# A change to a kernel

A Trainium2 kernel in raw Bass. Each change is traced through the code before it is run; then its result is given, and at the end why.

## The inputs

From the reference program:

~~~python
D_MODEL = 1024
BATCH = 1
SEQ = 256
DEPTH = 2
DEC_BATCH = 1
DEC_SEQ = 256
PAST_LEN = 128
GRID_W = 64
Q_BLOCK = 128
HEAD_DIM = 64
EPS = 1e-6
A_HEADS = 8
A_KV_HEADS = 2
A_GROUP = A_HEADS // A_KV_HEADS
A_WIDTH = A_HEADS * HEAD_DIM
A_KV_WIDTH = A_KV_HEADS * HEAD_DIM
ROT_FREQS = HEAD_DIM // 4
ROPE_THETA = 10000.0
B_HEADS = 4
B_V_DIM = 2 * HEAD_DIM
B_QK_WIDTH = B_HEADS * 2 * HEAD_DIM
B_WIDTH = B_HEADS * B_V_DIM
N_BRANCHES = 2
IN_COLS = A_WIDTH + 2 * A_KV_WIDTH + 2 * B_QK_WIDTH + B_WIDTH + N_BRANCHES * D_MODEL
REL_BUCKETS = 32
REL_MAX_DIST = 128
N_EXPERTS = 16
N_GROUPS = 4
EXPERTS_PER_GROUP = N_EXPERTS // N_GROUPS
TOP_K = 2
D_FF_EXPERT = 512
kernel_name = 'hybrid_gqa_diffattn_grouped_moe_encoder'
_drawn_inputs = setup_inputs
def setup_inputs(seed: int = 0) -> dict:
    key = jax.random.key(seed)
    ks = jax.random.split(key, 32)
    f32 = jnp.float32
    def nrm(k, shape, scale):
        return jax.random.normal(k, shape, f32) * scale
    return {
        'x_prompt': nrm(ks[0], (BATCH, SEQ, D_MODEL), 1.0),
        'x_sample': nrm(ks[1], (DEC_BATCH, DEC_SEQ, D_MODEL), 1.0),
        'c_prompt': nrm(ks[2], (BATCH, D_MODEL), 1.0),
        'c_sample': nrm(ks[3], (DEC_BATCH, D_MODEL), 1.0),
        'w_ada': nrm(ks[4], (DEPTH, D_MODEL, 6 * D_MODEL), 0.5 * D_MODEL ** -0.5),
        'b_ada': nrm(ks[5], (DEPTH, 6 * D_MODEL), 0.02),
        'norm_attn': 1.0 + nrm(ks[6], (DEPTH, D_MODEL), 0.02),
        'norm_ffn': 1.0 + nrm(ks[7], (DEPTH, D_MODEL), 0.02),
        'w_in': nrm(ks[8], (DEPTH, D_MODEL, IN_COLS), D_MODEL ** -0.5),
        'q_norm_a': 1.0 + nrm(ks[9], (DEPTH, HEAD_DIM), 0.02),
        'k_norm_a': 1.0 + nrm(ks[10], (DEPTH, HEAD_DIM), 0.02),
        'lambda_q1': nrm(ks[11], (DEPTH, HEAD_DIM), 0.1),
        'lambda_k1': nrm(ks[12], (DEPTH, HEAD_DIM), 0.1),
        'lambda_q2': nrm(ks[13], (DEPTH, HEAD_DIM), 0.1),
        'lambda_k2': nrm(ks[14], (DEPTH, HEAD_DIM), 0.1),
        'subln_b': 1.0 + nrm(ks[15], (DEPTH, B_V_DIM), 0.02),
        'rel_bias': nrm(ks[16], (REL_BUCKETS, B_HEADS), 0.5),
        'w_branch_a': nrm(ks[17], (DEPTH, A_WIDTH, D_MODEL), A_WIDTH ** -0.5),
        'w_branch_b': nrm(ks[18], (DEPTH, B_WIDTH, D_MODEL), B_WIDTH ** -0.5),
        'w_out': nrm(ks[19], (DEPTH, D_MODEL, D_MODEL), D_MODEL ** -0.5),
        'w_router': nrm(ks[20], (D_MODEL, N_EXPERTS), D_MODEL ** -0.5),
        'router_bias': nrm(ks[21], (N_EXPERTS,), 0.01),
        'w_gate': nrm(ks[22], (DEPTH, N_EXPERTS, D_MODEL, D_FF_EXPERT), D_MODEL ** -0.5),
        'w_up': nrm(ks[23], (DEPTH, N_EXPERTS, D_MODEL, D_FF_EXPERT), D_MODEL ** -0.5),
        'w_down': nrm(ks[24], (DEPTH, N_EXPERTS, D_FF_EXPERT, D_MODEL), D_FF_EXPERT ** -0.5),
        'final_norm': 1.0 + nrm(ks[25], (D_MODEL,), 0.02),
    }
def setup_inputs(seed=0):
    import zlib
    import numpy as np
    out = dict(_drawn_inputs(seed))
    spreads = {}
    factors = {'norm_attn': 3.598,
     'q_norm_a': 8.0,
     'k_norm_a': 5.418,
     'lambda_q1': 3.363,
     'lambda_k1': 3.605,
     'lambda_q2': 3.302,
     'lambda_k2': 3.561,
     'subln_b': 3.761,
     'final_norm': 2.797}
    for name, (base, spread) in spreads.items():
        noise = np.random.default_rng([zlib.crc32(name.encode()), seed]).standard_normal(out[name].shape)
        drawn = base * np.exp(spread * noise) if base else spread * noise
        out[name] = __import__('jax').numpy.asarray(drawn.astype(out[name].dtype))
    for name, factor in factors.items():
        out[name] = (out[name] * factor).astype(out[name].dtype)
    return out
~~~

## The kernel

This version passes the check below. Parts that the changes do not touch are left out, as marked.

~~~python
import math
from contextlib import ExitStack
import numpy as np
import concourse.bass as bass
from concourse import mybir
F32 = mybir.dt.float32
F32R = mybir.dt.float32r
I32 = mybir.dt.int32
ALU = mybir.AluOpType
ACT = mybir.ActivationFunctionType
AX = mybir.AxisListType.X
P = 128
D = 1024
KC = D // P
SEQ = 256
GROUPS = 2
TOK = SEQ * GROUPS
TT = TOK // P
DEPTH = 2
HD = 64
A_HEADS = 8
A_GROUP = 4
B_HEADS = 4
GRID_W = 64
EPS = 1e-6
SCALE = HD ** -0.5
NE = 16
NG = 4
EPG = NE // NG
FF = 512
FC = FF // P
MODS = 6
MC = MODS * KC
MAX_TILES = 2 * TOK // P + NE
TILE_ROWS = MAX_TILES * P
BUCKETS = 32
BIG = 1e30
CONST_COLS = {}
# ... lines 39 to 44 left out
CONST_W = _at
KEPT_W = CONST_COLS["bucket"][0]
RING = 6
ADA = MC * P // 512
ADA_FIRST = 2 * KC // 4
SLOT = {"ada0": 1, "ada1": 2, "ada2": 0, "ada3": 3, "qa": 1, "kva": 2, "qb": 0, "kb": 3, "vb": 1}
SLOT.update({f"ada{i}": (2, 0, 3, 1)[(i - ADA_FIRST) % 4] for i in range(ADA_FIRST, ADA)})
SLOT.update({"ga0": 2, "gb0": 0, "bra": 3, "brb": 1, "ga1": 2, "gb1": 0, "wo0": 2, "wo1": 0})
BLOCKS = list(SLOT)
TURN = {b: sum(1 for a in BLOCKS[:i] if SLOT[a] == SLOT[b]) for i, b in enumerate(BLOCKS)}
SLOT_BLOCKS = [sum(1 for b in BLOCKS if SLOT[b] == s) for s in range(RING)]
PARTS = {"qa": 8, "bra": 2}
W_IN = {"qa": (0, 512), "kva": (512, 256), "qb": (768, 512), "kb": (1280, 512), "vb": (1792, 512),
        "ga0": (2304, 512), "ga1": (2816, 512), "gb0": (3328, 512), "gb1": (3840, 512)}
EXPERT_SLOTS = ((1, 2, 0), (3, 4, 5))
PARTS_BEFORE = 16
LAST_PARTS = ((12, 8, 4), (6, 2, 0))
W_GROUPS = [("qa", c) for c in range(4)] + [("kva", 0), ("kva", 1)] + [("qb", c) for c in range(4)] + \
# ... lines 63 to 65 left out
OUT_GROUPS = len(W_GROUPS) - KC
W_BUFS = 4
QKV_GROUPS = 18
def group_no(block, c):
    return W_GROUPS.index((block, c))
def group_key(n):
    block, c = W_GROUPS[n]
    if block == "vb":
        return "vb3"
    if block == "kva":
        return ("ka", "va")[c]
    if block[:2] == "wo":
        return "out", int(block[2]) * 4 + c
    if block[0] == "g":
        return block[:2], int(block[2]) * 4 + c
    return f"{block}{c}"
PAR = {"norm_attn": 0, "norm_ffn": KC, "subln": 2 * KC, "q_norm": 2 * KC + 1, "k_norm": 2 * KC + 2,
       "neg_lam": 2 * KC + 3, "b_ada": 2 * KC + 4}
PAR_W = 2 * KC + 4 + MC
def lam_init(layer):
    return 0.8 - 0.6 * math.exp(-0.3 * layer)
def constants():
    c = np.zeros((P, CONST_W), np.float32)
    def put(name, value):
        at, n = CONST_COLS[name]
        c[: value.shape[0], at:at + n] = value
# ... lines 92 to 123 left out
A_UNITS = [("A", c, half, g) for g in range(GROUPS) for c in range(A_GROUP) for half in range(2)]
B_UNITS = [("B", h, 0, g) for g in range(GROUPS) for h in range(B_HEADS)]
UNITS = A_UNITS + B_UNITS
N_UNITS = len(UNITS)
LAG = {"scores": 0, "turn": 2, "values": 3, "subln": 4}
ATT_STEPS = N_UNITS + LAG["subln"]
ADA_STEP = {2 + 2 * n: ADA_FIRST + n for n in range(ADA - ADA_FIRST)}
QKV_ORDER = ["qa0", "qa1", "qa2", "qa3", "ka", "va", "qb0", "turn_va", "rope0", "qb1", "rope1", "qb2", "rope2",
             "qb3", "rope3", "kb0", "rope4", "kb1", "kb2", "kb3", "vb0", "vb1", "vb2", "vb3"]
GROUP_AFTER = {group_key(n - W_BUFS): n for n in range(W_BUFS, QKV_GROUPS)}
GROUP_STEP = {ATT_STEPS - W_BUFS + n: QKV_GROUPS + n for n in range(W_BUFS)}
def attention_steps():
    for i in range(ATT_STEPS):
        for stage, back in LAG.items():
            u = i - back
            if 0 <= u < N_UNITS and not (stage == "subln" and UNITS[u][0] == "A"):
                yield i, stage, u
        if i in ADA_STEP:
            yield i, "ada_rows", ADA_STEP[i]
        if i - 1 in ADA_STEP:
            yield i, "ada_cols", ADA_STEP[i - 1]
def merge_steps():
    for half in range(2):
        for gate, y in (("ga", "ya"), ("gb", "yb")):
            for j in range(4 * half, 4 * half + 4):
                yield gate, y, j
MERGE_AHEAD = 1
BRANCH_STEP = 21
def merge_order():
    n = len(list(merge_steps()))
    for i in range(n + MERGE_AHEAD):
        if i < n:
            yield "gate", i
        if i >= MERGE_AHEAD:
            yield "branch", i - MERGE_AHEAD
# ... lines 159 to 172 left out
def psum_uses(keys):
    turn, count, out = {}, [0] * 8, {}
    for key, ring in keys:
        k = turn.get(ring, 0)
        turn[ring] = k + 1
        bank = ring[k % len(ring)]
        out[key] = (bank, count[bank])
        count[bank] += 1
    return out, count
def setup_uses():
    yield "rows0", (0, 1)
    yield "rows1", (0, 1)
def back_uses():
    for c in range(KC):
        yield ("back", c), (c,)
# ... lines 188 to 228 left out
def final_uses():
    yield from back_uses()
    yield ("sumsq", 0), (0,)
    for half in range(2):
        for t in range(TT):
            yield ("y", t, half), ((4, 5), (6, 7))[half]
SHIFT_ACT = (0, 2, 4, 5, 7)
SCALE_DVE = (0, 4)
def build_trunk(nc, t_in, y_prompt, y_sample):
# ... lines 238 to 243 left out
    with ctx:
        def sb(name, shape, dt=F32):
            return ctx.enter_context(nc.sbuf_tensor(name, shape, dt))
        def sem(name):
            return ctx.enter_context(nc.semaphore(name))
        h2_dram = nc.dram_tensor("rows_by_token", (TOK, D), F32, kind="Internal").ap()
        y_dram = nc.dram_tensor("y_by_choice", (2 * TOK, D), F32, kind="Internal").ap()
        rel_dram = nc.dram_tensor("bias_by_distance", (P, B_HEADS, 512), F32, kind="Internal").ap()
        with ExitStack() as under:
            ring = [under.enter_context(nc.sbuf_tensor(f"ring{s}", [P, 4096], F32)) for s in range(RING)]
            hT = under.enter_context(nc.sbuf_tensor("hT", [P, KC, TOK], F32))
# ... lines 255 to 262 left out
        with ExitStack() as under:
            zone = under.enter_context(nc.sbuf_tensor("zone", [P, 13 * 1024], F32))
# ... lines 265 to 267 left out
        def part(at, n):
            return z[:, at:at + n]
        def part_r(at, n):
            return zr[:, at:at + n]
        w_low = [w[:, :] for w in w_lo] + [w_hi[:, :, :, :].rearrange("p b k n -> p (b k n)"),
                                           x_hi[:, :, :].rearrange("p c t -> p (c t)")]
# ... lines 274 to 307 left out
        with ExitStack() as under:
            tmp = under.enter_context(nc.sbuf_tensor("tmp", [P, 2, TOK], F32))
        br_hi = sb("br_hi", [P, 2, 4, P], F32R)
        root = sb("root", [P, 2, TOK])
        squares = root[:, :, SEQ:TOK]
        silu = tmp
        act_rows = root[:, 0, :]
        rstd = sb("rstd", [P, TOK])
        params = sb("params", [P, DEPTH, PAR_W])
        cur = sb("cur", [P, PAR_W])
        fin = sb("fin", [P, KC])
        cg = sb("cg", [P, GROUPS, KC])
        cs = sb("cs", [P, KC, 32])
        mod = sb("mod", [P, MC, GROUPS])
        mul1 = sb("mul1", [P, 2, KC, GROUPS])
        w_rout = sb("w_rout", [P, KC, NE])
        rb = sb("rb", [P, NE])
        lam_s = sb("lam_s", [P, 3, 2, DEPTH])
        eps = sb("eps", [P, 1])
        nmax = sb("nmax", [P, 3, 2, 2])
        psums = sb("psums", [P, 3, 2, 2])
        inv = sb("inv", [P, 3, 2, 2])
        sc = part(10240, 64).rearrange("p (t e) -> p t e", t=TT)
        biased = part(10304, 64).rearrange("p (t e) -> p t e", t=TT)
        small = part(10368, 160).rearrange("p (i e) -> p i e", i=10)
        wide = part(10528, 320).rearrange("p (i t e) -> p i t e", i=5, t=TT)
        pick = part(10848, 128).rearrange("p (i t e) -> p i t e", i=2, t=TT)
        logits = zone[0:NE, 12288:12288 + TOK]
        gw = sb("gw", [P, 2, TT])
        slots = sb("slots", [P, 2, TT])
        slot_place = sb("slot_place", [P, 2, 2 * TT])
        reached = part(9216, 200).rearrange("p (m i) -> p m i", m=2 * TT)
        in_tile = part(9416, 192).rearrange("p (m i) -> p m i", m=2 * TT)
        at_place = part(8192, 1024).rearrange("p (m r) -> p m r", m=2 * TT)
        row_f = part(9608, 3 * MAX_TILES).rearrange("p (w i) -> p w i", w=3)
        row_i = sb("row_i", [P, 2, MAX_TILES], I32)
        row_now = sb("row_now", [P, 2, 2], I32)
        four = sb("four", [P, 4, TT])
# ... lines 346 to 352 left out
        bank = [ctx.enter_context(nc.psum_tensor(f"bank{b}", [P, 512], F32)) for b in range(8)]
        def K(name, rows=P):
            at, n = CONST_COLS[name]
            return const[0:rows, at:at + n]
        names = ["mod_ready", "ada_rows", "x_hi_ready", "x_lo_ready", "w_hi_ready", "w_lo_ready",
                 "vaT_ready", "sq_ready", "sumsq_ready", "xn_ready", "h_ready_a", "h_ready_v", "qkb_ready",
# ... lines 359 to 363 left out
        S = {n: sem(n) for n in names}
# ... lines 365 to 382 left out
        part_hi_ready = sem("part_hi_ready")
        part_lo_ready = sem("part_lo_ready")
        part_used = sem("part_used")
        aT_done = sem("aT_done")
        aT_hi_ready = sem("aT_hi_ready")
# ... lines 388 to 416 left out
            def __init__(self, eng, handle):
                self.eng, self.handle, self.n = eng, handle, 0
            def step(self, ins):
                ins.then_inc(self.handle, 1)
                self.n += 1
            def last(self):
                self.eng.wait_ge(self.handle, self.n)
        def wait_full(eng, use, key):
            b, n = use[key]
            eng.wait_ge(full[b], n + 1)
            return bank[b]
        def freed(ins, use, key):
            ins.then_inc(free[use[key][0]], 1)
        def pairs_of(eng):
            eng.wait_ge(S["plan_ready"], 1)
            before = eng.value_load(plan_i[0:1, 0:1], min_val=0, max_val=(DEPTH - 1) * MAX_TILES // 2)
            rest = eng.value_load(plan_i[0:1, 2:3], min_val=NE // 2 - 1, max_val=MAX_TILES // 2 - 1)
            return before, rest
        def wait_landed(eng, layer, b):
            s = SLOT[b]
            all_parts = sum(PARTS.get(x, 1) for x in BLOCKS if SLOT[x] == s)
            parts = sum(PARTS.get(x, 1) for x in BLOCKS if SLOT[x] == s and TURN[x] <= TURN[b])
            eng.wait_ge(landed[s], layer * (16 * all_parts) + 16 * parts)
        def group_view(slot, b, c):
            n = W_IN[b][1] if b in W_IN else 512
            return slot[:, 0:KC * n].rearrange("p (k n) -> p k n", k=KC)[:, :, c * P:(c + 1) * P]
        def wait_h(eng, c):
            if c in SHIFT_ACT:
                eng.wait_ge(S["h_ready_a"], KC - len(SCALE_DVE) + SHIFT_ACT.index(c) + 1)
            else:
                eng.wait_ge(S["h_ready_v"], [k for k in range(KC) if k not in SHIFT_ACT].index(c) + 1)
        @block.sync
        def _(sp):
            def load(layer, b):
# ... lines 451 to 459 left out
                elif b == "bra":
                    dst = dst.rearrange("p (k n) -> p k n", k=A_GROUP)
                    for half in range(2):
                        src = t_in["w_branch_a"][layer:layer + 1, half * 256:(half + 1) * 256, :]\
                            .rearrange("o (k p) n -> p (o k) n", p=HD)
                        sp.dma_start(dst[half * HD:(half + 1) * HD], src).then_inc(landed[SLOT[b]], 16)
                    return
                elif b == "brb":
                    src = t_in["w_branch_b"][layer:layer + 1, :, :].rearrange("o (k p) n -> p (o k) n", p=P)
# ... lines 469 to 474 left out
                if b == "qa":
                    dst = dst.rearrange("p k (c two d) -> p k c two d", two=2, d=HD)
                    src = src.rearrange("p k (two c d) -> p k two c d", two=2, d=HD)
                    for c in range(A_GROUP):
                        for half in range(2):
                            sp.dma_start(dst[:, :, c, half, :], src[:, :, half, c, :]).then_inc(landed[SLOT[b]], 16)
                    return
                sp.dma_start(dst, src).then_inc(landed[SLOT[b]], 16)
            def load_rows_back(pairs, layer):
                for par in range(2):
                    sp.wait_ge(y_stored[par], pairs * 16 + 16)
                nc.sync.sem_inc(sp_passed, 1)
                for t in range(TT):
                    sp.dma_start(got_both[:, :, t, :],
                                 y_dram.rearrange("(j t p) d -> p j t d", j=2, p=P)[:, :, t, :])\
                      .then_inc(got_rows[t], 16)
            for t in range(TT):
                x_in = t_in[("x_prompt", "x_sample")[t // 2]]
                sp.dma_start(got[0][:, t, :], x_in[0, (t % 2) * P:(t % 2 + 1) * P, :]).then_inc(in_x[t], 16)
            for layer in range(DEPTH):
                sp.wait_ge(planned, layer + 1)
                nc.sync.sem_inc(sp_passed, 1)
                before = sp.value_load(plan_i[0:1, 1:2], min_val=0, max_val=DEPTH * MAX_TILES // 2)
                for b in BLOCKS:
                    if not TURN[b]:
                        par = 0 if SLOT[b] in EXPERT_SLOTS[0] else 1
                        left = LAST_PARTS[par][EXPERT_SLOTS[par].index(SLOT[b])]
                        sp.wait_ge(part_used, before * 12 + PARTS_BEFORE - left)
                        nc.sync.sem_inc(sp_passed, 1)
                    if b == "qa" and layer:
                        load_rows_back(before, layer)
                    if TURN[b]:
                        sp.wait_ge(used[SLOT[b]], layer * SLOT_BLOCKS[SLOT[b]] + TURN[b])
                    load(layer, b)
                for k, (name, s) in enumerate(zip(("w_gate", "w_up", "w_down"), EXPERT_SLOTS[0])):
                    sp.wait_ge(used[s], layer * SLOT_BLOCKS[s] + SLOT_BLOCKS[s])
                    sp.dma_start(ring[s][:, :].rearrange("p (k n) -> p k n", k=(KC, KC, FC)[k]),
                                 t_in[name][layer:layer + 1, 0, :, :].rearrange("o (k p) n -> p (o k) n", p=P))\
                      .then_inc(w_landed[0][k], 16)
                sp.wait_ge(planned, layer + 2)
                nc.sync.sem_inc(sp_passed, 1)
                done_before = sp.value_load(plan_i[0:1, 0:1], min_val=0, max_val=(DEPTH - 1) * MAX_TILES // 2)
                rest = sp.value_load(plan_i[0:1, 2:3], min_val=NE // 2 - 1, max_val=MAX_TILES // 2 - 1)
                def expert_of(tile):
                    return sp.value_load(plan_i[0:1, bass.ds(tile + 4, 1)], min_val=0, max_val=NE - 1)
                def load_weights(k, e, par):
                    name = ("w_gate", "w_up", "w_down")[k]
                    sp.dma_start(ring[EXPERT_SLOTS[par][k]][:, :].rearrange("p (k n) -> p k n", k=(KC, KC, FC)[k]),
                                 t_in[name][layer:layer + 1, bass.ds(e, 1), :, :]
                                 .rearrange("o e (k p) n -> p (o e k) n", p=P))\
                      .then_inc(w_landed[par][k], 16)
                e1 = expert_of(1)
                for k in range(3):
                    load_weights(k, e1, 1)
                def expert(p, par):
                    at = (done_before + p) * 12 + 2 + 6 * par
                    e = expert_of(p * 2 + par + 2)
                    for k, after in enumerate((0, 2, 6)):
                        sp.wait_ge(part_used, PARTS_BEFORE + at + after)
                        load_weights(k, e, par)
                with sp.Fori(0, rest) as p:
                    for par in range(2):
                        expert(p, par)
            sp.wait_ge(planned, DEPTH + 1)
            pairs = sp.value_load(plan_i[0:1, 1:2], min_val=0, max_val=DEPTH * MAX_TILES // 2)
            load_rows_back(pairs, DEPTH)
            for t in range(TT):
                sp.wait_ge(y_rows_a, t + 1)
                sp.wait_ge(y_rows_v, t + 1)
                out = (y_prompt, y_sample)[t // 2]
                sp.dma_start(out[0, (t % 2) * P:(t % 2 + 1) * P, :], y_tok[:, t, :]).then_inc(stored, 16)
            sp.wait_ge(stored, 16 * TT)
        @block.tensor
        def _(pe):
            mm = nc.tensor.matmul
            def take(use, key):
                b, n = use[key]
                if n:
                    pe.wait_ge(free[b], n)
                return bank[b]
            def done(use, key, ins):
                ins.then_inc(full[use[key][0]], 1)
            def mm3(out, hi, lo, x_first, x_second, start, stop):
                mm(out, lo, x_first, start=start, stop=False)
                mm(out, hi, x_second, start=False, stop=False)
                return mm(out, hi, x_first, start=False, stop=stop)
            def in_group(key, n, first=False, before=0):
                b, c = W_GROUPS[n]
                ps = take(layer_use, key)
                pe.wait_ge(S["w_lo_ready"], n + 1)
                low = group_view(w_lo[SLOT[b]], b, c)
                for k in range(KC):
                    if first:
                        pe.wait_ge(S["x_lo_ready"], before + k + 1)
                    ins = mm3(ps[:, :], w_hi[:, n % W_BUFS, k, :], low[:, k, :], x_hi[:, k, :], x_lo[:, k, :],
                              k == 0, k == KC - 1)
                done(layer_use, key, ins)
            def sumsq(use, key, count):
                ps = take(use, key)
                pe.wait_ge(S["sumsq_ready"], count)
                done(use, key, mm(ps[:, :], K("ones"), tmp[:, 0, :], start=True, stop=True))
            def ada_rows(layer, i):
                b = f"ada{i}"
                ps = take(layer_use, ("ada_rows", i))
                wait_landed(pe, layer, b)
                w = ring[SLOT[b]][:, :].rearrange("p (k n) -> p k n", k=KC)
                for k in range(KC):
                    j = k % 4
                    ins = mm(ps[32 * j:32 * (j + 1), :], cs[:, k, :], w[:, k, :], start=(k < 4), stop=(k >= KC - 4))
                done(layer_use, ("ada_rows", i), ins)
                nc.tensor.drain().then_inc(used[SLOT[b]], 1)
            def ada_cols(i):
                ps = take(layer_use, ("ada_cols", i))
                pe.wait_ge(S["ada_rows"], i + 1)
                for q in range(4):
                    ins = nc.tensor.transpose(ps[:, q * P:(q + 1) * P], tmp[:, i % 2, q * P:(q + 1) * P], K("ident"))
                done(layer_use, ("ada_cols", i), ins)
            nc.tensor.sem_inc(part_used, PARTS_BEFORE)
            pe.wait_ge(in_const, 16)
            pe.wait_ge(in_rows, 16 * 7)
# ... lines 595 to 598 left out
            def bias_by_distance():
                pe.wait_ge(set_bias, 1)
                for h in range(B_HEADS):
                    ps = take(layer_use, ("bias", h))
                    done(layer_use, ("bias", h), mm(ps[:, :], relb_wide[0:BUCKETS, h, :], bucket[0:BUCKETS, :],
                                                    start=True, stop=True))
            def rms_wide():
                ps = take(layer_use, ("sumsq", 0))
                pe.wait_ge(x_diag_ready, TT)
                for t in range(TT):
                    ins = mm(ps[:, t * P:(t + 1) * P], K("ones"), x_diag[:, t, :], start=True, stop=True)
                done(layer_use, ("sumsq", 0), ins)
# ... lines 611 to 623 left out
            def back_squares(use, nth):
                ps = take(use, ("sumsq", 0))
                for c in range(KC):
                    pe.wait_ge(S["sq_ready"], 2 * KC * nth + c + 1)
                    ins = mm(ps[:, :], K("ones"), hT[:, c, :], start=(c == 0), stop=(c == KC - 1))
                done(use, ("sumsq", 0), ins)
            for layer in range(DEPTH):
# ... lines 631 to 786 left out
                def turn_rows(n, par, nth):
                    pe.wait_ge(xg_landed[par], nth * 16)
                    for c in range(KC):
                        ins = nc.tensor.transpose(bank[4 + c // 4][:, (c % 4) * P:(c % 4 + 1) * P],
                                                  xg[:, par, c * P:(c + 1) * P], K("ident"))
                    ins.then_inc(xgT_done, 1)
                def turn_act(n):
                    pe.wait_ge(a_ready, n + 2)
                    for f in range(FC):
                        ins = nc.tensor.transpose(bank[6][:, f * P:(f + 1) * P], act_rows[:, f * P:(f + 1) * P], K("ident"))
                    ins.then_inc(aT_done, 1)
                def gate_or_up(k_, par, q, at):
                    wv = w_low[EXPERT_SLOTS[par][k_]].rearrange("p (k n) -> p k n", k=KC)
                    hi = part_hi[q[0]].rearrange("p (k n) -> p k n", k=KC // 2)
                    h = q[1]
                    pe.wait_ge(part_lo_ready, at + 1)
                    out = bank[k_][:, :]
                    for k in range(KC // 2):
                        c = h * (KC // 2) + k
                        mm(out, xg_hi[:, par, c, :], wv[:, c, :], start=(c == 0), stop=False)
                        mm(out, xg_lo[:, par, c, :], hi[:, k, :], start=False, stop=False)
                        ins = mm(out, xg_hi[:, par, c, :], hi[:, k, :], start=False, stop=(c == KC - 1))
                    ins.then_inc(part_used, 1)
                def down(par, q, at):
                    wv = w_low[EXPERT_SLOTS[par][2]].rearrange("p (k n) -> p k n", k=FC)
                    hi = part_hi[q[0]].rearrange("p (k n) -> p k n", k=FC // 2)
                    pe.wait_ge(part_lo_ready, at + 1)
                    for k in range(FC // 2):
                        f = q[1] * (FC // 2) + k
                        for half in range(2):
# ... lines 817 to 820 left out
                            ins = mm(out, aT_hi[:, f, :], hi[:, k, cols], start=False, stop=(f == FC - 1))
                    ins.then_inc(part_used, 1)
                def gate(n, par, h, at):
                    if h == 0:
                        pe.wait_ge(xg_hi_ready, n + 1)
                        pe.wait_ge(xg_lo_ready, n + 1)
                        pe.wait_ge(silu_ready, n + 1)
                    gate_or_up(0, par, (at[0], h), at[1])
                def expert(p, par, last=False):
                    n = (before + p) * 2 + par
                    ends_here = last and par == 1
                    first = 2 + 6 * par
                    at = (before + p) * 12 + first
                    buf = [(first + i) % 4 for i in range(6)]
                    if not ends_here:
                        turn_rows(n + 1, 1 - par, before + p + 1 + par)
                    pe.wait_ge(a_ready, n + 1)
                    gate_or_up(1, par, (buf[0], 0), at)
                    gate_or_up(1, par, (buf[1], 1), at + 1)
                    if not ends_here:
                        gate(n + 1, 1 - par, 0, (buf[2], at + 2))
                    turn_act(n)
                    if not ends_here:
                        gate(n + 1, 1 - par, 1, (buf[3], at + 3))
                    d = 2 if ends_here else 4
                    pe.wait_ge(aT_hi_ready, n + 1)
                    pe.wait_ge(aT_lo_ready, n + 1)
                    pe.wait_ge(y_ready, n + 1)
                    down(par, (buf[d], 0), at + d)
                    down(par, (buf[d + 1], 1), at + d + 1)
# ... lines 851 to 869 left out
        def _(act):
# ... lines 871 to 893 left out
            act.wait_ge(zeroed, 1)
            af(cs[:, :, 0:GROUPS].rearrange("p k g -> p g k"), cg[:, :, :], ACT.Silu).then_inc(set_act, 1)
            act.wait_ge(set_dve, 1)
            af(lam_s[:, 1, :, :], lam_s[:, 0, :, :], ACT.Exp).then_inc(set_act, 1)
            for t in range(TT):
                act.wait_ge(in_x[t], 16)
                af(x_square, got[0][:, t, :], ACT.Square, accum_out=x_rms[:, 0, t:t + 1]).then_inc(x_mean, 1)
                act.wait_ge(x_mean, t + 1)
            af(x_rms[:, 1, :], x_rms[:, 0, :], ACT.Sqrt, bias=eps[:, 0:1], scale=1.0 / D).then_inc(x_mean, 1)
            act.wait_ge(x_rstd, 1)
            act.wait_ge(in_const, 16)
            for t in range(TT):
                af(x_diag[:, t, :], K("ident"), ACT.Identity, scale=x_rms[:, 0, t:t + 1]).then_inc(x_diag_ready, 1)
            def rel_bias_rows():
                for h in range(B_HEADS):
                    ps = wait_full(act, layer_use, ("bias", h))
                    freed(nc.scalar.copy(rel_rows[:, h, :], ps[:, :]), layer_use, ("bias", h))
                for h in range(B_HEADS):
                    b, n = layer_use[("bias", h)]
                    act.wait_ge(free[b], n + 1)
                nc.scalar.sem_inc(rel_ready, 1)
            def norm_square(use, what, c, out):
                b, n = use[(what, c)]
                act.wait_ge(free[b], n + 1)
                af(out[:, c, :], xT[:, c, :], ACT.Square).then_inc(S["sq_ready"], 1)
            def norm_root(use, which):
                ps = wait_full(act, use, ("sumsq", which))
                freed(af(root[:, 0, :], ps[:, :], ACT.Sqrt, bias=eps[:, 0:1], scale=1.0 / D), use, ("sumsq", which))
            def high_part(layer, n):
                b, c = W_GROUPS[n]
                if n >= W_BUFS:
                    wait_full(act, layer_use, group_key(n - W_BUFS))
                if c == 0 or n == QKV_GROUPS - 4:
                    wait_landed(act, layer, b)
                    nc.scalar.sem_inc(passed, 1)
                nc.scalar.copy(w_hi[:, n % W_BUFS, :, :], group_view(ring[SLOT[b]], b, c)).then_inc(S["w_hi_ready"], 1)
            def weigh_first(layer):
                for t in range(TT):
                    act.wait_ge(got_rows[t], layer * 16)
                    af(got[0][:, t, :], got[0][:, t, :], ACT.Identity, scale=gw[:, 0, t:t + 1])\
                        .then_inc(S["got_weighed"], 1)
            def norm_split():
                for c in range(KC):
# ... lines 937 to 944 left out
                    if c not in SCALE_DVE:
                        ins.then_inc(S["h_ready_a"], 1)
                        act.wait_ge(S["h_ready_a"], [k for k in range(KC) if k not in SCALE_DVE].index(c) + 1)
                        ins = nc.scalar.copy(x_hi[:, c, :], hT[:, c, :])
                    ins.then_inc(S["x_hi_ready"], 1)
            def norm_shift():
                for n, c in enumerate(SHIFT_ACT):
                    act.wait_ge(S["xn_ready"], KC + n + 1)
                    for g in range(GROUPS):
                        h = hT[:, c, g * SEQ:(g + 1) * SEQ]
                        ins = af(h, h, ACT.Identity, bias=mod[:, 3 * KC + c, g:g + 1], scale=mul1[:, 1, c, g:g + 1])
                    ins.then_inc(S["h_ready_a"], 1)
            def ada_copy(i):
                ps = wait_full(act, layer_use, ("ada_rows", i))
                if i >= 2:
                    wait_full(act, layer_use, ("ada_cols", i - 2))
                nc.scalar.copy(tmp[:, i % 2, :], ps[:, :]).then_inc(S["ada_rows"], 1)
                act.wait_ge(S["ada_rows"], i + 1)
                nc.scalar.sem_inc(free[layer_use[("ada_rows", i)][0]], 1)
            for layer in range(DEPTH):
# ... lines 965 to 990 left out
                def head_root(r):
                    ps = wait_full(act, use, ("headsq", r))
                    if r >= 2:
                        act.wait_ge(S["rope_done"], r - 1)
                    freed(af(root[:, r % 2, :], ps[:, :], ACT.Sqrt, bias=eps[:, 0:1], scale=1.0 / HD), use, ("headsq", r))
                for q in QKV_ORDER:
# ... lines 997 to 1000 left out
                    elif q[:2] == "qa" or q == "ka":
# ... lines 1002 to 1004 left out
                        gamma = cur[:, PAR["k_norm"]:PAR["k_norm"] + 1] if r == 4 else cur[:, PAR["q_norm"]:PAR["q_norm"] + 1]
                        af(head_squares[:, r, :], ps[:, :], ACT.Square).then_inc(S["act_own"], 1)
                        roped += 1
                        af(dst, ps[:, :], ACT.Identity, scale=gamma).then_inc(S["act_own"], 1)
                        roped += 1
                        act.wait_ge(S["act_own"], roped)
# ... lines 1011 to 1023 left out
                def branch_high(n):
                    gate, _, j = steps[n]
                    if n >= 2:
                        wait_full(act, use, steps[n - 2][1:])
                    if j == 0:
                        wait_landed(act, layer, "br" + gate[1])
                        nc.scalar.sem_inc(passed, 1)
                    w = ring[SLOT["br" + gate[1]]][:, :].rearrange("p (k n) -> p k n", k=4)
                    nc.scalar.copy(br_hi[:, n % 2, :, :], w[:, :, j * P:(j + 1) * P]).then_inc(S["br_hi_ready"], 1)
                own = roped
                for i in range(ATT_STEPS):
# ... lines 1035 to 1065 left out
                    if 0 <= u < N_UNITS and UNITS[u][0] == "B":
# ... lines 1067 to 1069 left out
                        if nb >= 2:
                            wait_full(act, use, ("subln", u - 2))
                        af(squares[:, u % 2, :], ps[:, 0:SEQ], ACT.Square).then_inc(S["act_own"], 1)
                        af(qbT[:, c, g * SEQ:(g + 1) * SEQ], ps[:, 0:SEQ], ACT.Identity,
                           scale=cur[:, PAR["subln"]:PAR["subln"] + 1]).then_inc(S["act_own"], 1)
# ... lines 1075 to 1091 left out
                for n, (gate, y, j) in enumerate(steps):
                    ps = wait_full(act, use, (gate, j))
                    if n >= 2:
                        b, uses = use[steps[n - 2][1:]]
                        act.wait_ge(free[b], uses + 1)
                    af(gates[:, n % 2, :], ps[:, :], ACT.Sigmoid).then_inc(S["gate_ready"], 1)
                    if n == 0:
                        act.wait_ge(S["ob_ready"], len(B_UNITS))
# ... lines 1100 to 1122 left out
                ps = wait_full(act, use, "scores")
                af(sc[:, :, :].rearrange("p t e -> p (t e)"), ps[:, 0:TT * NE], ACT.Sigmoid).then_inc(S["score_ready"], 1)
                act.wait_ge(S["score_ready"], 1)
                nc.scalar.sem_inc(free[use["scores"][0]], 1)
                for half in range(2):
                    for t in range(TT):
                        ps = wait_full(act, use, ("rows", t, half))
                        nc.scalar.copy(rows_tok[:, t, half * 512:(half + 1) * 512], ps[:, :])\
                            .then_inc(S["rows_ready"], 1)
                        act.wait_ge(S["rows_ready"], TT * half + t + 1)
                        nc.scalar.sem_inc(free[use[("rows", t, half)][0]], 1)
                before, rest = pairs_of(act)
                def high(k, p, par, h, buf, at):
                    act.wait_ge(part_used, PARTS_BEFORE + at + 1 - len(part_hi))
                    if h == 0:
                        act.wait_ge(w_landed[par][k], (before + p) * 16 + 16)
                    nc.scalar.copy(part_hi[buf], ring[EXPERT_SLOTS[par][k]][:, h * 2048:(h + 1) * 2048])\
                        .then_inc(part_hi_ready, 1)
                def rows_high(n, par):
                    act.wait_ge(xgT_done, n + 1)
                    for half in range(2):
                        ins = nc.scalar.copy(xg_hi[:, par, 4 * half:4 * half + 4, :].rearrange("p c n -> p (c n)"),
                                             bank[4 + half][:, :])
                    ins.then_inc(xg_hi_ready, 1)
                def expert(p, par, last=False):
                    n = (before + p) * 2 + par
                    ends_here = last and par == 1
                    first = 2 + 6 * par
                    at = (before + p) * 12 + first
                    buf = [(first + i) % 4 for i in range(9)]
                    q = p + par
                    if not ends_here:
                        rows_high(n + 1, 1 - par)
                    act.wait_ge(part_used, PARTS_BEFORE + at)
                    af(silu[:, par, :], bank[0][:, :], ACT.Silu).then_inc(silu_ready, 1)
                    d = 2 if ends_here else 4
                    if not ends_here:
                        high(0, q, 1 - par, 1, buf[3], at + 3)
                    for h in range(2):
                        high(2, p, par, h, buf[d + h], at + d + h)
                    act.wait_ge(aT_done, n + 1)
                    nc.scalar.copy(aT_hi.rearrange("p f n -> p (f n)"), bank[6][:, :]).then_inc(aT_hi_ready, 1)
                    if not ends_here:
                        for h in range(2):
                            high(1, q, 1 - par, h, buf[6 + h], at + 6 + h)
                    if not last:
                        high(0, p + 1, par, 0, buf[8], at + 8)
                    act.wait_ge(part_used, PARTS_BEFORE + at + (4 if ends_here else 6))
                    act.wait_ge(y_stored[par], (before + p) * 16 + 16)
                    for half in range(2):
                        ins = nc.scalar.copy(y_row[:, par, half * 512:(half + 1) * 512], bank[2 + half][:, :])
                    ins.then_inc(y_ready, 1)
                for h in range(2):
                    high(0, 0, 0, h, h, before * 12 + h)
                act.wait_ge(h2_out, layer * (16 * TT) + 16 * TT)
                nc.scalar.sem_inc(passed, 1)
                for h in range(2):
                    high(1, 0, 0, h, 2 + h, before * 12 + 2 + h)
                rows_high(before * 2, 0)
                high(0, 0, 1, 0, 0, before * 12 + 4)
                with act.Fori(0, rest) as p:
                    for par in range(2):
                        expert(p, par)
                for par in range(2):
                    expert(rest, par, last=True)
            weigh_first(DEPTH)
            for c in range(KC):
                norm_square(final_use, "back", c, hT)
            norm_root(final_use, 0)
            for t in range(TT):
                ps = wait_full(act, final_use, ("y", t, 0))
                nc.scalar.copy(y_tok[:, t, 0:512], ps[:, :]).then_inc(y_rows_a, 1)
                act.wait_ge(y_rows_a, t + 1)
                nc.scalar.sem_inc(free[final_use[("y", t, 0)][0]], 1)
        @block.vector
        def _(dve):
            v = nc.vector
            own0 = Own(dve, zeroed)
            own0.step(v.memset(cs[:, :, :], 0.0))
            own0.step(v.memset(eps[:, :], EPS))
            own0.step(v.memset(plan_f[:, :], 0.0))
            own0.step(v.memset(ends[:, :, :], 0.0))
            own0.last()
# ... lines 1206 to 1239 left out
            def add_square(own, before, c):
                if c == 0:
                    return
                dve.wait_ge(S["sq_ready"], before + c + 1)
                first = mT[:, 0, :] if c == 1 else tmp[:, 0, :]
                if c > 1:
                    own.last()
                ins = v.tensor_tensor(tmp[:, 0, :], first, mT[:, c, :], ALU.add)
                if c < KC - 1:
                    own.step(ins)
                else:
                    ins.then_inc(S["sumsq_ready"], 1)
            def low_part(n):
                b, c = W_GROUPS[n]
                dve.wait_ge(S["w_hi_ready"], n + 1)
                v.tensor_tensor(group_view(w_lo[SLOT[b]], b, c), group_view(ring[SLOT[b]], b, c),
                                w_hi[:, n % W_BUFS, :, :].bitcast(F32), ALU.subtract).then_inc(S["w_lo_ready"], 1)
            def norm_scale(c):
                if c not in SCALE_DVE:
                    v.tensor_tensor(hT[:, c, :], xT[:, c, :], rstd[:, :], ALU.mult).then_inc(S["xn_ready"], 1)
                    return
                for g in range(GROUPS):
                    tok = slice(g * SEQ, (g + 1) * SEQ)
                    ins = v.scalar_tensor_tensor(hT[:, c, tok], xT[:, c, tok], mul1[:, 0, c, g:g + 1], rstd[:, tok],
                                                 ALU.mult, ALU.mult)
                ins.then_inc(S["xn_ready"], 1)
            def norm_low(c):
                dve.wait_ge(S["x_hi_ready"], c + 1)
                if c not in SCALE_DVE:
                    v.tensor_tensor(x_lo[:, c, :], hT[:, c, :], x_hi[:, c, :].bitcast(F32), ALU.subtract)\
                        .then_inc(S["x_lo_ready"], 1)
                    return
                for g in range(GROUPS):
                    tok = slice(g * SEQ, (g + 1) * SEQ)
                    ins = v.scalar_tensor_tensor(x_lo[:, c, tok], hT[:, c, tok], mod[:, c, g:g + 1],
                                                 x_hi[:, c, tok].bitcast(F32), ALU.add, ALU.subtract)
                ins.then_inc(S["x_lo_ready"], 1)
# ... lines 1277 to 1289 left out
            def ada_sum(own, i):
                ps = wait_full(dve, layer_use, ("ada_cols", i))
                parts = ps[:, :].rearrange("p (q j r) -> p q r j", q=4, j=4)
                own.step(v.tensor_reduce(mod[:, 4 * i:4 * i + 4, :], parts[:, :, 0:GROUPS, :], AX, ALU.add))
                own.last()
                v.sem_inc(free[layer_use[("ada_cols", i)][0]], 1)
            def ada_finish(own, which, m0, m1):
                bada = cur[:, PAR["b_ada"] + m0:PAR["b_ada"] + m1]
                own.step(v.tensor_tensor(mod[:, m0:m1, :], mod[:, m0:m1, :],
                                         bada.unsqueeze(2).to_broadcast([P, m1 - m0, GROUPS]), ALU.add))
                own.last()
                at = PAR[("norm_attn", "norm_ffn")[which]]
                sc_ = 3 * KC * which + KC
                own.step(v.scalar_tensor_tensor(mul1[:, which, :, :], mod[:, sc_:sc_ + KC, :], 1.0,
                                                cur[:, at:at + KC].unsqueeze(2).to_broadcast([P, KC, GROUPS]),
                                                ALU.add, ALU.mult))
                own.last()
                v.sem_inc(S["mod_ready"], 1)
            def norm_rstd(own, use, which):
                b, n = use[("sumsq", which)]
                dve.wait_ge(free[b], n + 1)
                own.step(v.reciprocal(rstd[:, :], root[:, 0, :]))
                own.last()
            def add_gated(use, key, j, which):
                ps = wait_full(dve, use, key)
                for g in range(GROUPS):
                    x = xT[:, j, g * SEQ:(g + 1) * SEQ]
                    ins = v.scalar_tensor_tensor(x, ps[:, g * SEQ:(g + 1) * SEQ],
                                                 mod[:, 3 * KC * which + 2 * KC + j, g:g + 1], x, ALU.mult, ALU.add)
                freed(ins, use, key)
            def combine(own, use, layer, nth):
                for t in range(TT):
                    dve.wait_ge(S["got_weighed"], nth * TT + t + 1)
                    v.scalar_tensor_tensor(got[0][:, t, :], got[1][:, t, :], gw[:, 1, t:t + 1], got[0][:, t, :],
                                           ALU.mult, ALU.add).then_inc(S["mix_ready"], 1)
                for c in range(KC):
                    add_gated(use, ("back", c), c, 1)
            for layer in range(DEPTH):
# ... lines 1328 to 1366 left out
                def both_groups(ap):
                    return ap.rearrange("p (g t) -> p g t", g=GROUPS)
# ... lines 1369 to 1402 left out
                def branch_low(n):
                    gate, _, j = steps[n]
                    cols = slice(j * P, (j + 1) * P)
                    at = SLOT["br" + gate[1]]
                    dve.wait_ge(S["br_hi_ready"], n + 1)
                    v.tensor_tensor(w_lo[at][:, :].rearrange("p (k n) -> p k n", k=4)[:, :, cols],
                                    ring[at][:, :].rearrange("p (k n) -> p k n", k=4)[:, :, cols],
                                    br_hi[:, n % 2, :, :].bitcast(F32), ALU.subtract).then_inc(S["br_lo_ready"], 1)
# ... lines 1411 to 1488 left out
                def out_low(n):
                    gate, c, src = ("ga", n, qaT) if n < 4 else ("gb", n - 4, qbT)
                    dve.wait_ge(S["o_hi_ready"], n + 1)
                    v.tensor_tensor(o_lo[gate][c], src[:, c, :], o_hi[gate][c].bitcast(F32), ALU.subtract)\
                        .then_inc(S["o_lo_ready"], 1)
                for c in range(4):
                    out_low(c)
                def merged_low(c):
                    dve.wait_ge(S["x_hi_ready"], KC + c + 1)
                    v.tensor_tensor(x_lo[:, c, :], mT[:, c, :], x_hi[:, c, :].bitcast(F32), ALU.subtract)\
                        .then_inc(S["x_lo_ready"], 1)
# ... lines 1500 to 1681 left out
                before, rest = pairs_of(dve)
                def low(k, par, h, buf, at):
                    dve.wait_ge(part_hi_ready, at + 1)
                    cols = slice(h * 2048, (h + 1) * 2048)
                    v.tensor_tensor(w_low[EXPERT_SLOTS[par][k]][:, cols], ring[EXPERT_SLOTS[par][k]][:, cols],
                                    part_hi[buf].bitcast(F32), ALU.subtract)\
                        .then_inc(part_lo_ready, 1)
                def rows_low(n, par):
                    dve.wait_ge(xg_hi_ready, n + 1)
                    for half in range(2):
                        at = (slice(None), par, slice(4 * half, 4 * half + 4), slice(None))
                        ins = v.tensor_tensor(xg_lo[at].rearrange("p c n -> p (c n)"), bank[4 + half][:, :],
                                              xg_hi[at].rearrange("p c n -> p (c n)").bitcast(F32), ALU.subtract)
                    ins.then_inc(xg_lo_ready, 1)
                def expert(p, par, last=False):
                    n = (before + p) * 2 + par
                    ends_here = last and par == 1
                    first = 2 + 6 * par
                    at = (before + p) * 12 + first
                    buf = [(first + i) % 4 for i in range(9)]
                    if not ends_here:
                        rows_low(n + 1, 1 - par)
                        low(0, 1 - par, 1, buf[3], at + 3)
                    d = 2 if ends_here else 4
                    low(2, par, 0, buf[d], at + d)
                    dve.wait_ge(part_used, PARTS_BEFORE + at + 2)
                    dve.wait_ge(silu_ready, n + 2)
                    v.tensor_tensor(act_rows, bank[1][:, :], silu[:, par, :], ALU.mult).then_inc(a_ready, 1)
                    low(2, par, 1, buf[d + 1], at + d + 1)
                    dve.wait_ge(aT_hi_ready, n + 1)
                    v.tensor_tensor(aT_lo.rearrange("p f n -> p (f n)"), bank[6][:, :],
                                    aT_hi.rearrange("p f n -> p (f n)").bitcast(F32), ALU.subtract)\
                        .then_inc(aT_lo_ready, 1)
                    if not ends_here:
                        for h in range(2):
                            low(1, 1 - par, h, buf[6 + h], at + 6 + h)
                    if not last:
                        low(0, par, 0, buf[8], at + 8)
# ... lines 1720 to 1741 left out
        def _(pool):
# ... lines 1743 to 1748 left out
            for layer in range(DEPTH):
# ... lines 1750 to 1762 left out
                def gather(par, index):
                    pool.indirect_dma_start(xg[:, par, :], None, h2_dram,
                                            bass.IndirectOffsetOnAxis(ap=index, axis=0),
                                            bounds_check=TOK - 1, oob_is_err=False).then_inc(xg_landed[par], 16)
                def scatter(par, index):
                    pool.indirect_dma_start(y_dram, bass.IndirectOffsetOnAxis(ap=index, axis=0), y_row[:, par, :],
                                            None, bounds_check=2 * TOK - 1, oob_is_err=False).then_inc(y_sent[par], 16)
                pool.wait_ge(S["index_ready"], 1)
                pool.wait_ge(h2_out, layer * (16 * TT) + 16 * TT)
# ... lines 1772 to 1775 left out
                def index_of(which, tile, par):
                    now = row_now[:, which, par:par + 1]
                    nc.gpsimd.tensor_copy(now, row_i[:, which, bass.ds(tile, 1)]).then_inc(index_now, 1)
                    nc.gpsimd.drain()
                    return now
                def expert(p, par, last=False):
                    n = (before + p) * 2 + par
                    tile = p * 2 + par
                    if not last:
                        pool.wait_ge(xgT_done, n + 1)
                        nc.gpsimd.sem_inc(passed, 1)
                        gather(par, index_of(0, tile + 2, par))
                    pool.wait_ge(y_ready, n + 2)
                    nc.gpsimd.sem_inc(passed, 1)
                    scatter(par, index_of(1, tile, par))
                    pool.wait_ge(y_sent[par], (before + p) * 16 + 16)
                    nc.gpsimd.sem_inc(y_stored[par], 16)
# ... lines 1793 to 1798 left out
_INS = ["x_prompt", "x_sample", "c_prompt", "c_sample", "w_ada", "b_ada", "norm_attn", "norm_ffn", "w_in", "q_norm_a",
        "k_norm_a", "lambda_q1", "lambda_k1", "lambda_q2", "lambda_k2", "subln_b", "rel_bias", "w_branch_a",
        "w_branch_b", "w_out", "w_router", "router_bias", "w_gate", "w_up", "w_down", "final_norm"]
def kernel(**inputs):
# ... lines 1803 to 1808 left out
    for name, a in given.items():
        arrays[f"in_{name}"] = a
        t_in[name] = nc.dram_tensor(f"in_{name}", a.shape, mybir.dt.from_np(a.dtype), kind="ExternalInput").ap()
    outs = [nc.dram_tensor(f"out_{i}", (1, SEQ, D), F32, kind="ExternalOutput").ap() for i in range(2)]
# ... lines 1813 to 1816 left out
~~~

## The check

Each version is built for the chip and then run in the instruction-level simulator with its race detector on. The run must end, and the outputs must be finite and agree with the reference within bounds. A version can fail by a data race, a semaphore race, a deadlock, NaN or inf, wrong values, a read of memory that it has not written, or a refusal by the build. The simulator fills memory that was never written with NaN and refuses most reads of bytes that still belong to an earlier tile. The race detector takes semaphore waits and drains, with what follows from them, as order. Queue order serves between TensorE's matmuls and transposes, except in the row-tile case below; on another engine it does not order a compute instruction's write after an earlier compute instruction's read, whatever the distance. It also counts as data races, when nothing orders them, two engines on one PSUM bank and 32-partition quadrant, reads included; two matmuls from different row tiles of one tiling mode into one bank and quadrant; and two Pool instructions in which different Q7 cores both read or both write the same 16 partitions, the cores being counted from each operand's start partition. A wait on an engine's compute instruction covers its earlier compute instructions. Most reads of SBUF or PSUM bytes last written under another tensor's name are refused, padding included.

## Change 1, to the kernel above

~~~diff
--- before.py
+++ after.py
@@ -496,10 +496,10 @@
                 nc.sync.sem_inc(sp_passed, 1)
                 before = sp.value_load(plan_i[0:1, 1:2], min_val=0, max_val=DEPTH * MAX_TILES // 2)
                 for b in BLOCKS:
-                    if not TURN[b]:
+                    if layer and not TURN[b]:
                         par = 0 if SLOT[b] in EXPERT_SLOTS[0] else 1
                         left = LAST_PARTS[par][EXPERT_SLOTS[par].index(SLOT[b])]
-                        sp.wait_ge(part_used, before * 12 + PARTS_BEFORE - left)
+                        sp.wait_ge(part_lo_ready, before * 12 - left)
                         nc.sync.sem_inc(sp_passed, 1)
                     if b == "qa" and layer:
                         load_rows_back(before, layer)
@@ -530,7 +530,7 @@
                     at = (done_before + p) * 12 + 2 + 6 * par
                     e = expert_of(p * 2 + par + 2)
                     for k, after in enumerate((0, 2, 6)):
-                        sp.wait_ge(part_used, PARTS_BEFORE + at + after)
+                        sp.wait_ge(part_lo_ready, at + after)
                         load_weights(k, e, par)
                 with sp.Fori(0, rest) as p:
                     for par in range(2):
~~~

### Trace

1. Hunk 1, in the `for b in BLOCKS` loop: the guard becomes `if layer and not TURN[b]`, so layer 0 drops four waits and four `sp_passed` increments. In layer 1 the wait moves from `part_used` (PE, offset 16) to `part_lo_ready` (DVE, no offset). It guards DMA writes to ring slots 1, 2, 0, 3. Hunk 2, in `expert` of sync: the same semaphore swap, guarding reloads of all six ring slots.

2. Who reads a ring slot in the expert phase? `high` on ScalarE copies `ring[...]` into `part_hi[buf]`; `low` on VectorE subtracts `part_hi[buf]` from `ring[...]` into `w_low`. PE's `gate_or_up` and `down` read `w_low` and `part_hi`, not ring. `low` starts with `dve.wait_ge(part_hi_ready, at + 1)`, so its increment of `part_lo_ready` also stands for the ScalarE read. Counting `low` is therefore sufficient for ring, if the numbers match.

3. Is part index equal to DVE issue order? In `expert`, `low` runs at at+3, at+4, at+5, at+6, at+7, at+8, and at advances by 6. First pair: at=2 gives 5..10, at=8 gives 11..16. Parts 0..4 belong to left-out lines; PE's `wait_ge(part_lo_ready, at + 1)` uses the same numbering. The last pair, base B: par 0 gives B+5..B+9, par 1 with d=2 gives B+10, B+11. Total T=B+12, no gaps.

4. Loop thresholds, pair p with base b=12p. Par 0, at=b+2: gate needs its parts done, 0 and 1 for p=0 (count 2), or b-2, b-1 later (count b); the wait is b+2. Up is parts b+2, b+3, count b+4; wait at+2=b+4. Down is b+6, b+7, count b+8; wait at+6=b+8. Par 1, at=b+8: gate b+4, b+5, count b+6, wait b+8; up b+8, b+9, count and wait b+10; down b+12, b+13, count and wait b+14. All suffice, at p=0, a middle p and p=rest-1.

5. Layer 1 thresholds `before * 12 - left`, T=before*12. Last pair: gate0 ends at count T-12, up0 T-8, down0 T-4, gate1 T-6. `LAST_PARTS` gives 12, 8, 4 for slots 1, 2, 0 and 6 for slot 3. Each matches exactly. At run time `rest` is at least 7, so T is at least 96 and the value stays positive.

6. Does layer 0 lose any order? `before` would be 0, the old wait 16-left, and PE's opening `sem_inc(part_used, PARTS_BEFORE)` alone met it. No expert had run. The dropped `sp_passed` increments have no waiter in the printed lines.

7. Did the old wait also protect `w_low` against PE's earlier reads? New `low` at index at overwrites what part at-12 or so used. It follows `high`, which waits `part_used, PARTS_BEFORE + at + 1 - len(part_hi)`; with four buffers that means part at-4 is used. PE is therefore past the older tile, and `part_hi[buf]` has the same cover.

8. Across layers, could layer 1 write `w_lo`, `w_hi` or `x_hi` while PE still reads them as `w_low`? ScalarE's last expert waits `PARTS_BEFORE + at + 4`, which is T used, before `y_row`; its layer 1 copies come after. `low_part` waits `w_hi_ready`. The got rows wait both `y_stored`, which follows `y_ready`. PE's own `ada_rows` follow its last `down` in queue order. None leans on the old SP wait.

9. Semaphore order: can a new load increment `w_landed[par][k]` before ScalarE's wait for the old one? That wait precedes the h=0 copy; the new load follows `low` of h=1, which follows both copies. The chain orders it. `part_lo_ready` in the printed lines is incremented by VectorE alone.

10. Deadlock: `low` of a part precedes PE's use of it, so each new wait is met no later than the old one. VectorE's progress needs only weights already requested, as before. No cycle appears. The subtraction of `left` on a register expression was already there.

11. Weighing: no count falls short and no lost order lacks a substitute. The riskiest new access is the early DMA into ring while PE still multiplies that tile; it is closed by PE reading only `w_low` and `part_hi`, and by `act.wait_ge(part_used, PARTS_BEFORE + at + 1 - len(part_hi))`. A small doubt remains over how the builder bounds `before * 12 - left`, whose declared minimum is negative. The forecast is a pass.

Verdict before the run: it passes the check (chance of passing: 87 in 100).

### Result

The version read memory that it had not written, or went out of bounds.

~~~text
RuntimeError: Attempt to read data for sbuf tensor w_lo1 (id: 14) accessed memory that's potentially conflicting with
  - ring1 (line 253, 
~~~

## Why change 1 failed

Another version passed the same check. Against the failing version (the hunks that bear on the fault; 4 others are left out):

~~~diff
--- before.py
+++ after.py
@@ -496,10 +497,10 @@
                 nc.sync.sem_inc(sp_passed, 1)
                 before = sp.value_load(plan_i[0:1, 1:2], min_val=0, max_val=DEPTH * MAX_TILES // 2)
                 for b in BLOCKS:
-                    if layer and not TURN[b]:
+                    if not TURN[b]:
                         par = 0 if SLOT[b] in EXPERT_SLOTS[0] else 1
                         left = LAST_PARTS[par][EXPERT_SLOTS[par].index(SLOT[b])]
-                        sp.wait_ge(part_lo_ready, before * 12 - left)
+                        sp.wait_ge(part_used, before * 12 + PARTS_BEFORE - left)
                         nc.sync.sem_inc(sp_passed, 1)
                     if b == "qa" and layer:
                         load_rows_back(before, layer)
@@ -530,7 +531,7 @@
                     at = (done_before + p) * 12 + 2 + 6 * par
                     e = expert_of(p * 2 + par + 2)
                     for k, after in enumerate((0, 2, 6)):
-                        sp.wait_ge(part_lo_ready, at + after)
+                        sp.wait_ge(part_used, PARTS_BEFORE + at + after)
                         load_weights(k, e, par)
                 with sp.Fori(0, rest) as p:
                     for par in range(2):
~~~

The rule comes from the check as the message applies it: most reads under one tensor's name of bytes last written under another are refused. `w_lo1` and `ring1` share bytes. The overlay lines are not printed, but `ring` is allocated inside a closed `ExitStack() as under`, and `low` subtracts `part_hi` from `ring[...]` into `w_low[...]`, evidently in place.

TensorE reads those bytes as `wv`, so a slot is free only after its matmuls. `part_lo_ready` counts VectorE's subtractions, which come before them. In layer 0, at `p = 0`, `par = 0`, `at = 2`, the gate wait became `part_lo_ready` 2: both halves are subtracted, which is exactly the count that TensorE's own wait before the second half asks for, so its matmuls still come after. The DMA then rewrites `ring1`, and a later matmul reads `w_lo1`. This reload is the likely pair; the message names the tensors, not the instructions.

The second hunk shown restores `part_used` at `PARTS_BEFORE + at + after`, 18 here, which means two parts multiplied. The first restores it for the next layer's first loads. Together they cure the fault.

A chip is exposed too: nothing orders the DMA after the matmuls, and the Trainium skill's architecture overview calls unsynchronised access to the same memory a real hazard. Raw weights could stand in for low parts; this was not run on a chip.

The trace in hindsight. Step 2 went wrong: "PE's `gate_or_up` and `down` read `w_low` and `part_hi`, not ring." It took different names for different memory. Step 7 and step 11 rested on the same assumption: step 7 weighed VectorE's writes to `w_low` and not the DMA's, and step 11 took the early DMA into ring to be closed by PE reading only `w_low` and `part_hi`. Step 8's "None leans on the old SP wait" is false for the same reason, because the old wait kept layer 1's first loads off bytes that TensorE may still read as `w_low`. The counts in steps 3 to 5 are right, but they count subtractions instead of matmuls, so step 4's "All suffice" does not follow.

The printed code argued for the overlay. `ring` sits in a scope that closes before the kernel runs. `w_low` for slots 4 and 5 is made of `w_hi` and `x_hi`, and `SLOT` gives the layer blocks only slots 0 to 3. Kept apart, six ring slots and six `w_low` slots of 16 KiB take 192 KiB, and `zone`, unless its own closed scope lays it over them, adds 52 KiB, 244 KiB against 224 KiB active. The earlier phase also had its reloads wait on `used`, which TensorE raises.

Step 6 was right that dropping the layer 0 waits is harmless: `PARTS_BEFORE` already met them.

To carry over. When a change moves a DMA's reuse wait from the last consumer's semaphore to an earlier stage's, establish whether the later consumer reads the same bytes under another name, by looking at closed allocation scopes and the space total, before accepting the count.
